# A change to a kernel

A Trainium2 kernel in raw Bass. Each change is traced through the code before it is run; then its result is given, and at the end why.

## The inputs

From the reference program:

~~~python
D_MODEL = 2048
BATCH = 1
SEQ = 256
DEPTH = 1
CHUNK = 64
N_MIXERS = 2
N_RWKV = (DEPTH + N_MIXERS - 1) // N_MIXERS
N_MAMBA = DEPTH // N_MIXERS
RWKV_HEAD = 64
RWKV_HEADS = D_MODEL // RWKV_HEAD
LORA_DECAY = 96
LORA_ICLR = 96
LORA_VALUE = 64
LORA_GATE = 256
GN_EPS = 64e-5
SSM_INNER = 2 * D_MODEL
SSM_HEAD = 64
SSM_HEADS = SSM_INNER // SSM_HEAD
SSM_GROUPS = 8
SSM_HPG = SSM_HEADS // SSM_GROUPS
SSM_STATE = 128
SSM_CONV = 4
SSM_BC = SSM_GROUPS * SSM_STATE
SSM_CONV_DIM = SSM_INNER + 2 * SSM_BC
SSM_PROJ = SSM_INNER + SSM_CONV_DIM + SSM_HEADS
FFN_HIDDEN = 5504
FFN_CONV = 3
RMS_EPS = 1e-6
N_MOD = 6
ATTN_WIDTH = D_MODEL // 2
HEAD_DIM = 64
N_Q_HEADS = ATTN_WIDTH // HEAD_DIM
N_KV_HEADS = 2
GROUP = N_Q_HEADS // N_KV_HEADS
KV_WIDTH = N_KV_HEADS * HEAD_DIM
WINDOW = 128
BLOCK = 128
RNN_WIDTH = D_MODEL - ATTN_WIDTH
RNN_HEAD_DIM = 128
N_RNN_HEADS = RNN_WIDTH // RNN_HEAD_DIM
MIX_WIDTH = ATTN_WIDTH + RNN_WIDTH
D_FF = 4 * D_MODEL
EPS = 1e-6
def setup_inputs(seed=0):
    out = dict(first_inputs(seed))
    for name, value in second_inputs(seed + 1).items():
        if name != "x":
            out[name + "_2"] = value
    return out
def setup_inputs(seed=0):
    import zlib
    import numpy as np
    out = dict(_drawn_inputs(seed))
    spreads = {}
    factors = {'rwkv_w1': 3.418,
     'rwkv_w2': 3.391,
     'rwkv_a0': 2.79,
     'rwkv_ln_b': 8.0,
     'ffn_conv_b': 8.0,
     'rnn_lb_logits_2': 8.0,
     'rnn_norm_gain_2': 2.827,
     'attn_sinks_2': 2.728,
     'attn_out_gain_2': 3.177}
    for name, (base, spread) in spreads.items():
        noise = np.random.default_rng([zlib.crc32(name.encode()), seed]).standard_normal(out[name].shape)
        drawn = base * np.exp(spread * noise) if base else spread * noise
        out[name] = jnp.asarray(drawn.astype(out[name].dtype))
    for name, factor in factors.items():
        out[name] = (out[name] * factor).astype(out[name].dtype)
    return out
~~~

## The kernel

This version passes the check below. Parts that the changes do not touch are left out, as marked.

~~~python
from contextlib import ExitStack
import numpy as np
import concourse.bass as bass
from concourse import mybir
ALU = mybir.AluOpType
ACT = mybir.ActivationFunctionType
AX = mybir.AxisListType.X
F32 = mybir.dt.float32
FR = mybir.dt.float32r
U32 = mybir.dt.uint32
P = 128
T = 256
D = 2048
ND = D // P
# ... lines 15 to 19 left out
NU = DFF // P
KAPPA = float(np.exp(-0.5))
# ... lines 22 to 27 stand in the diff
    ("norm_ffn_pre", 16), ("norm_ffn_post", 16), ("rwkv_mu", 96), ("rwkv_w0", 16), ("rwkv_a0", 16),
    ("rwkv_k_k", 16), ("rwkv_k_a", 16), ("rwkv_r_k", 16), ("rwkv_ln_w", 16), ("rwkv_ln_b", 16),
# ... lines 30 to 36 left out
    at, out = 0, {}
# ... lines 38 to 41 left out
VOFF, NVEC = offsets(VEC_FIELDS)
# ... lines 43 to 49 left out
        self.sem, self.n = sem, len(names)
# ... lines 51 to 61 left out
        self.groups, self.tile0 = groups, tile0
        self.first, self.end = groups[0][0]["number"], groups[-1][-1]["number"] + 1
# ... lines 64 to 68 left out
def two_blocks(nc, A):
    ctx = ExitStack()
    with ctx:
        def sem(name):
            return ctx.enter_context(nc.semaphore("s_" + name))
        def sb(stack, name, shape, dt=F32):
            return stack.enter_context(nc.sbuf_tensor(name, shape, dt))
        numbers = [0]
# ... lines 77 to 83 stand in the diff
                    for kc in range(8)]
        tiles_planned = [0]
# ... lines 86 to 106 left out
        def flat(gm):
            return [c for chunks in gm.groups for c in chunks]
        wr, wo_ = A["rwkv_w_rkv"], A["rwkv_w_o"][0]
        quads = [[(4 * g, 4)] for g in range(4)]
        g_r, g_k, g_v = (plan_gemm(wr[0, i], quads, list(range(ND))) for i in range(3))
# ... lines 112 to 132 left out
        g_p = plan_gemm(A["w_in_2"][0], segs, list(range(ND)))
        g_o2 = plan_gemm(A["w_out_2"][0], quads, list(range(ND)))
        g_m = []
        for q in range(4):
            segs = [[(i, 4)] for i in range(16 * q, 16 * q + 16, 4)]
            f1 = plan_gemm(A["w_up_2"][0], segs, list(range(ND)))
            g_m.append((f1, plan_gemm(A["w_down_2"][0], quads, list(range(16 * q, 16 * q + 16)))))
# ... lines 140 to 148 stand in the diff
        for n, c in enumerate(flat(g_o)):
            stream += [c]
        for n, c in enumerate([c for f1, f2 in g_f for c in flat(f1) + flat(f2)]):
            stream += [c] + ([rest.pop(0)] if rest and n % 6 == 5 else [])
        stream += flat(g_p)
        end_p = len(stream)
        stream += flat(g_o2)
        for f1, f2 in g_m:
            stream += flat(f1) + flat(f2)
        end_m = len(stream)
        place = {c["number"]: i for i, c in enumerate(stream) if c["kind"] == "w"}
# ... lines 160 to 166 stand in the diff
        s_first, s_x0, s_l1 = sem("first"), sem("x0"), sem("l1")
# ... lines 168 to 173 stand in the diff
        s_sq, s_sqmm, s_ms, s_rt, s_rc, s_bc, s_rst = (
            sem("sq"), sem("sqmm"), sem("ms"), sem("rt"), sem("rc"), sem("bc"), sem("rst"))
        s_nm, s_h, s_pad, s_sh, s_mix, s_lora, s_lo = (
            sem("nm"), sem("h"), sem("pad"), sem("sh"), sem("mix"), sem("lora"), sem("lo"))
        s_xh, s_xl = sem("xh"), sem("xl")
# ... lines 179 to 194 left out
        zV = Steps(sem("zV"), "mean var rec nrm add out".split())
# ... lines 196 to 207 left out
                   + [x for n in range(MASKED) for x in (f"L{n}_0", f"L{n}_1", f"e{n + 2}", f"q{n + 2}", f"k{n + 2}")]
                   + "q7 k7 og0 og1 og2 og3 rs rc fin0 fin1 fin2 fin3".split())
# ... lines 210 to 215 stand in the diff
                for ch in chunks:
                    if ch is chunks[-1]:
                        chunk_done[ch["number"]] = (s_tile, gm.base[g] + ch["width"] // P)
# ... lines 219 to 221 left out
        X = sb(ctx, "X", [P, ND, T])
        V = sb(ctx, "V", [P, NVEC])
        C = sb(ctx, "C", [P, NCST])
        MOD = sb(ctx, "MOD", [P, 96])
        BT = sb(ctx, "BT", [P, 96])
        SC = sb(ctx, "SC", [P, 16])
        GA = sb(ctx, "GA", [P, 16])
        GB = sb(ctx, "GB", [P, 16])
        OMKA = sb(ctx, "OMKA", [P, 16])
        STA = sb(ctx, "STA", [P, P])
        NV = sb(ctx, "NV", [P, 2])
        RST = sb(ctx, "RST", [P, T])
        MX = sb(ctx, "MX", [P, 4, T])
        XX = sb(ctx, "XX", [P, 3, T])
        R = sb(ctx, "R", [P, ND, T])
        pair_wt = ctx.enter_context(nc.psum_tensor("ps01", [P, 2, 512], F32))
        pair_q = ctx.enter_context(nc.psum_tensor("ps23", [P, 2, 512], F32))
        banks = [pair_wt[:, 0, :], pair_wt[:, 1, :], pair_q[:, 0, :], pair_q[:, 1, :]]
        pair_yu = ctx.enter_context(nc.psum_tensor("ps45", [P, 2, 512], F32))
        banks += [pair_yu[:, 0, :], pair_yu[:, 1, :]]
        banks += [ctx.enter_context(nc.psum_tensor(f"ps{i}", [P, 512], F32)) for i in range(6, 8)]
        RAW, ACC, WH, WL = {}, {}, {}, {}
# ... lines 244 to 251 left out
        HV = sb(st_a, "HV", [P, ND, T + 1])
        TH = sb(st_a, "TH", [96, T])
        AL = sb(st_a, "AL", [96, T])
        SG = sb(st_a, "SG", [P, 2, T])
# ... lines 256 to 266 stand in the diff
        st_r.close()
        st_raw.close()
        st_s = ExitStack()
# ... lines 270 to 317 left out
        sb(st_g, "clear_of_e", [P, 2576])
        weight_rings(st_g, "d")
# ... lines 320 to 325 stand in the diff
        VT = flat_r[:, 2560:2816].rearrange("p (n m) -> p n m", n=2)
        DIST = flat_r[:, 2816:3072]
        SM = flat_r[:, 3072:3200].rearrange("p (h n) -> p h n", h=16)
# ... lines 329 to 331 left out
        def vec(name, j=0, n=None):
            at, size = VOFF[name]
            return V[:, at + j:at + j + (size - j if n is None else n)]
# ... lines 335 to 337 left out
        ident, ones, blk = cst("ident"), cst("ones"), cst("blk")
# ... lines 339 to 348 left out
        def xa(k):
# ... lines 350 to 368 left out
        def barrier(e, tally, counted=True):
            if counted:
# ... lines 371 to 382 stand in the diff
        xx_done += [(s_sqmm, 2 * ND + j + 1) for j in range(ND)]
        mx_done += [(s_xn, ND + j // 2 * 2 + 2) for j in range(ND)]
        xx_done += [(s_sqmm, 3 * ND + j + 1) for j in range(ND)]
        xx_done += [(s_sqmm, 4 * ND + j + 1) for j in range(ND)]
        mx_done += [(s_h, ND + j + 1) for j in range(8)]
        xx_done += [(s_sqmm, 5 * ND + j + 1) for j in range(8)]
        mx_done += [(s_xn, 2 * ND + j // 2 * 2 + 2) for j in range(ND)]
        xx_done += [(s_sqmm, 5 * ND + 8 + j + 1) for j in range(ND)]
# ... lines 391 to 409 stand in the diff
        READER = {"z": (aA, "s1"), "a": (aA, "a1"), "n": (aV, "max"), "nb": (aV, "kkn"), "bt0": (aA, "bkt0"),
                  "bt1": (aA, "bkt1"), "g0": (aV, "gm0"), "g1": (aV, "gm1"), "g2": (aV, "gm2"), "g3": (aV, "gm3"),
# ... lines 412 to 479 left out
        b_banks = o_banks + [banks[7][:, :]]
        f_uses = []
        for (a, a_end), (f1, f2) in zip(thirds, g_f):
# ... lines 483 to 489 stand in the diff
        def acc_of(tag, piece):
            return ACC[tag][:, 0 if tag == "b" else piece % 2, :]
        slot_of, landed, seen = [], [], [0] * RAWN
# ... lines 493 to 498 left out
        def sync_program(sp):
            for tag, lo, hi, free in ring_of:
                if free:
                    sp.wait_ge(*free)
                for i in range(lo, hi):
# ... lines 504 to 510 stand in the diff
                        sp.dma_start(dst(RAW[tag], slot_of[i]), src).then_inc(s_raw[slot_of[i]], 16)
            for q in range(4):
                sp.wait_ge(s_xn, 3 * ND + 4 * q + 4)
                sp.dma_start(A["out"][:, 4 * q:4 * q + 4, :], X[:, 4 * q:4 * q + 4, :]).then_inc(s_out, 16)
            sp.wait_ge(s_out, 64)
        def tensor_program(pe):
            tally = Tally()
            at = [0]
            last7 = [None]
# ... lines 520 to 532 stand in the diff
                                           ones[:, 0:1], start=True, stop=True)
                        mm.then_inc(s_adamm, 1)
                        last7[0] = (s_mod, piece + 1)
            def walk(number):
                walk_to(place[number] + 1)
            def stat(stage, j, n):
                if j == 0:
                    take7()
                pe.wait_ge(s_sq, sq_at[stage] + j + 1)
                i = (xx_at[stage] + j) % 3
                for t in range(2):
                    mm = pe.matmul(banks[7][:, t:t + 1], XX[:, i, t * P:(t + 1) * P], ones[:, 0:1],
                                   start=(j == 0 and t == 0), stop=(j == n - 1), skip_group_check=True)
                mm.then_inc(s_sqmm, 1)
            def over_rows(stage):
                pe.wait_ge(s_rc, rms_no[stage] + 1)
                for t in range(2):
                    mm = pe.matmul(banks[7][:, t * P:(t + 1) * P], NV[:, t:t + 1].to_broadcast([P, P]), ident,
                                   start=True, stop=True)
                mm.then_inc(s_bc, 1)
                last7[0] = (s_rst, rms_no[stage] + 1)
            def rms(stage, n, first=0):
                for j in range(first, n):
                    stat(stage, j, n)
                over_rows(stage)
            def stat_behind(stage):
                def hook(g, ci, half):
# ... lines 560 to 562 left out
            def rows_in_second(stage):
                def hook(g, ci, half):
# ... lines 565 to 567 left out
            def gemm(gm, acts, ready, limit, stage=None, hook=None):
                for g, chunks in enumerate(gm.groups):
                    nt = n_tiles(gm, g)
                    for ci, ch in enumerate(chunks):
                        walk(min(ch["number"] + 2, limit - 1))
                        tag = tag_of(place[ch["number"]])
                        w, width = ch["number"] % WN, ch["width"]
                        pe.wait_ge(s_wl, ch["number"] + 1)
                        for kk_, k in enumerate(ch["ks"]):
                            if g == 0:
                                if stage:
                                    stat(stage, k, ND)
                                pe.wait_ge(*ready(k))
                            for t in range(nt):
                                i = gm.base[g] + t
                                if k == 0 and tile_before[i] is not None:
                                    pe.wait_ge(s_ev, tile_before[i] + 1)
                                o = kk_ * width + t * P
                                bank = banks[tile_bank[i]]
                                pe.matmul(bank[:, :], WH[tag][:, w, o:o + P], acts(k), start=(k == 0), stop=False)
                                last = k == chunks[-1]["ks"][-1]
                                mm = pe.matmul(bank[:, 0:T], WL[tag][:, w, o:o + P], acts(k)[:, 0:T],
                                               start=False, stop=last)
                                if last:
                                    mm.then_inc(s_tile, 1)
                            if hook and kk_ == 1 and len(ch["ks"]) == 4:
                                hook(g, ci, 0)
                        if ch is not chunks[-1]:
                            mm.then_inc(s_used, 1)
                        if hook:
                            hook(g, ci, 1)
# ... lines 599 to 614 left out
            def side(r):
                b = r + 1 if r < 7 else None
                e = r - 2 if r > 1 else None
                if b is not None:
# ... lines 619 to 621 left out
                    bank = take("a", b, "z")
# ... lines 623 to 626 left out
                    bank = take("a", b, "a")
# ... lines 628 to 644 left out
                    over_heads(take("a", b, "nb"), NS).then_inc(aP.sem, 1)
                yield
# ... lines 647 to 653 stand in the diff
                    mm.then_inc(s_adamm, 1)
# ... lines 655 to 659 left out
                if b is not None:
                    pe.wait_ge(*aV(b, "bk"))
                    for gg in range(2):
                        bank = take("a", b, f"bt{gg}")
# ... lines 664 to 668 left out
                    for gg in range(2):
                        bank = [take("a", b, f"g{2 * gg + h}") for h in range(2)]
# ... lines 671 to 678 left out
                if e is not None:
                    pe.wait_ge(s_lw1, 16 * e + 16)
                    bank = take("e", e, "g")
# ... lines 682 to 841 left out
            def hgrn():
# ... lines 843 to 882 left out
                for step in range(5):
                    if step < 4:
                        bank = o_banks[step % 3]
# ... lines 886 to 901 left out
            def beside_o2():
                behind = stat_behind("o2")
                def hook(g, ci, half):
# ... lines 905 to 912 left out
                    if g == 0 and ci == 3 and half:
                        pe.wait_ge(*gV(0, "fin3"))
                        last7[0] = gV(0, "fin3")
# ... lines 916 to 939 stand in the diff
                weave(stage_t(r) if r < 8 else None, stage_s(r - 1) if 0 < r < 9 else None, side(r))
            at[0] = end_s
            barrier(pe, tally)
# ... lines 943 to 947 left out
            for f1, f2 in g_f:
                gemm(f1, xb, lambda k: (s_xl, split_at["f"] + k + 1), lim)
                gemm(f2, fa, lambda k, done=done: (s_fl, done + k + 1), lim,
                     hook=stat_behind("f2") if f2 is g_f[-1][1] else None)
# ... lines 952 to 958 left out
            for f1, f2 in g_m:
                first, final = f1 is g_m[0][0], f2 is g_m[-1][1]
                gemm(f1, xd, lambda k: (s_xl, split_at["m"] + k + 1), lim, stage="m" if first else None,
                     hook=rows_in_second("m") if first else None)
                gemm(f2, fb, lambda k, done=done: (s_fl, done + k + 1), lim,
                     hook=stat_behind("m2") if final else None)
                done += 16
            rms("m2", ND, 12)
        def scalar_program(act):
            tally = Tally()
            at = [0]
            def walk(number):
                while at[0] <= place[number]:
                    i = at[0]
                    item = stream[i]
                    at[0] += 1
                    if item["kind"] == "w":
                        n, size, tag = item["number"], item["size"], tag_of(i)
                        act.wait_ge(*landed[i])
                        if n >= WN:
                            act.wait_ge(*chunk_done[n - WN])
                        act.activation(WH[tag][:, n % WN, 0:size], RAW[tag][:, slot_of[i], 0:size],
                                       ACT.Copy).then_inc(s_wh, 1)
# ... lines 982 to 995 left out
            def rms(stage, tiles, ready):
                for j, src in enumerate(tiles):
                    act.wait_ge(*ready(j))
                    square(stage, j, src)
                root(stage)
# ... lines 1001 to 1005 left out
            def squared_behind(stage, gm, n_pg):
                def hook(g, ci, ch):
# ... lines 1008 to 1021 left out
            def gemm(gm, limit, evac, hook=None, evac_first=()):
                for g, chunks in enumerate(gm.groups):
                    for ci, ch in enumerate(chunks):
                        walk(min(ch["number"] + 2, limit - 1))
                        last = ch is chunks[-1]
                        if last and g in evac_first:
                            evac(gm, g)
                        if hook:
                            hook(g, ci, ch)
                        if last and g not in evac_first:
                            evac(gm, g)
            def evac_to(dst):
                def evac(gm, g):
                    for t in range(n_tiles(gm, g)):
                        i = gm.base[g] + t
                        act.wait_ge(s_tile, i + 1)
                        act.activation(dst(gm, g, t), banks[tile_bank[i]][:, 0:T], ACT.Copy).then_inc(s_evh, 1)
                return evac
# ... lines 1040 to 1051 stand in the diff
                    for j in range(4 * ci, 4 * ci + 4):
                        xa_hi(which, j)
                return hook
            def prenorm(stage, dst, scale, bias):
                for j in range(ND):
                    i = (mx_at[stage] + j) % 4
                    act.wait_ge(s_nm, nm_at[stage] + j + 1)
# ... lines 1059 to 1061 left out
                    act.activation(dst(j)[:, 0:T], MX[:, i, :], ACT.Copy).then_inc(s_xh, 1)
# ... lines 1063 to 1294 left out
            act.dma_start(V[:, :], A["vecs"]).then_inc(s_first, 16)
            act.dma_start(C[:, :], A["csts"]).then_inc(s_first, 16)
            act.dma_start(X[:, :, :], A["x"]).then_inc(s_x0, 16)
# ... lines 1298 to 1318 stand in the diff
            gemm(g_v, g_v.end, evac_to(to_v))
            barrier(act, tally)
# ... lines 1321 to 1323 left out
            barrier(act, tally)
            lim = g_p.end
            for j in range(ND):
                act.activation(XB[:, j, 0:T], R[:, j, :], ACT.Copy).then_inc(s_xh, 1)
# ... lines 1328 to 1334 stand in the diff
            for f1, f2 in g_f:
                for g, chunks in enumerate(f1.groups):
# ... lines 1337 to 1340 left out
                    for t in range(2 * nt):
# ... lines 1342 to 1345 left out
                        act.activation(UT[:, u, 2:T + 2], banks[tile_bank[i]][:, 0:T], ACT.Copy).then_inc(s_evh, 1)
                    if n_val:
                        act.wait_ge(s_fl, n_val)
                    for t in range(2 * nt):
# ... lines 1350 to 1352 left out
                        act.activation(CVR[:, u, :], UT[:, u, 2:T + 2], ACT.Identity,
                                       scale=V[:, cwo + 172 + tile:cwo + 172 + tile + 1],
# ... lines 1355 to 1384 left out
            for f1, f2 in g_m:
                for g, chunks in enumerate(f1.groups):
# ... lines 1387 to 1398 left out
                    for t in range(4):
                        act.wait_ge(s_y0, n_um + t + 1)
                        act.activation(FB[:, 4 * g + t, 0:T], UM[:, (n_um + t) % 4, :], ACT.Copy).then_inc(s_fh, 1)
# ... lines 1402 to 1406 left out
        def vector_program(dve):
            tally = Tally()
            at = [0]
            unread = []
            def ada_finish():
# ... lines 1412 to 1419 stand in the diff
                j = 2 * kc + k
# ... lines 1421 to 1427 stand in the diff
                    if piece > 1:
                        dve.wait_ge(s_adamm, piece if tag == "b" else piece - 1)
                    dve.tensor_scalar(acc, src, SC[:, j:j + 1], None, ALU.mult).then_inc(s_ada, 1)
            def walk_to(end):
                while at[0] < end:
                    i = at[0]
                    item, slot, tag = stream[i], slot_of[i], tag_of(i)
                    at[0] += 1
                    if i % 2:
                        ada_finish()
                    if item["kind"] == "w":
                        n, size = item["number"], item["size"]
                        dve.wait_ge(s_wh, n + 1)
                        dve.tensor_tensor(WL[tag][:, n % WN, 0:size], RAW[tag][:, slot, 0:size],
# ... lines 1442 to 1448 stand in the diff
            def walk(number):
                walk_to(place[number] + 1)
            def root_mean(stage, n):
                ada_finish()
                dve.wait_ge(s_sqmm, sq_at[stage] + n_sq[stage])
                dve.tensor_scalar(NV[:, :], banks[7][:, 0:2], 1.0 / n, 1e-6, ALU.mult, ALU.add).then_inc(s_ms, 1)
            def root_inverse(stage):
                dve.wait_ge(s_rt, rms_no[stage] + 1)
                dve.reciprocal(NV[:, :], NV[:, :]).then_inc(s_rc, 1)
# ... lines 1458 to 1460 left out
            def rms(stage, n):
                root(stage, n)
                dve.wait_ge(s_rst, rms_no[stage] + 1)
# ... lines 1464 to 1468 left out
            def gemm(gm, limit, evac, hook=None, evac_first=()):
                for g, chunks in enumerate(gm.groups):
                    for ci, ch in enumerate(chunks):
                        last = ch is chunks[-1]
                        if last and g in evac_first:
                            evac(gm, g)
                        walk(min(ch["number"] + 2, limit - 1))
                        if hook:
                            hook(g, ci)
                        if last and g not in evac_first:
                            evac(gm, g)
            def evac_to(dst):
                def evac(gm, g):
                    for t in range(n_tiles(gm, g)):
                        i, d = gm.base[g] + t, dst(gm, g, t)
                        dve.wait_ge(s_evh, tally.up("evh"))
                        dve.tensor_tensor(d, banks[tile_bank[i]][:, T:2 * T], d, ALU.add).then_inc(s_ev, 1)
                return evac
            def accumulate(gm, g):
                for t in range(n_tiles(gm, g)):
                    i, d = gm.base[g] + t, to_r(gm, g, t)
                    dve.wait_ge(s_tile, i + 1)
# ... lines 1491 to 1510 stand in the diff
                        if j < 4 * ci + 4:
                            xa_mix(which, j)
# ... lines 1513 to 1515 left out
            def residual(stage, lo=None, first=None):
                rms(stage, D)
                for jj in range(8 + (2 if lo else 1)):
                    u = mx_at[stage] + 2 * jj
                    if jj < 8:
                        dve.wait_ge(*mx_done[u - 3])
                        dve.wait_ge(s_rs, xn_at[stage] + 2 * jj + 2)
                        dve.tensor_tensor(MX[:, u % 4:u % 4 + 2, :], R[:, 2 * jj:2 * jj + 2, :],
                                          RST[:, None, :].to_broadcast([P, 2, T]), ALU.mult).then_inc(s_pm, 1)
# ... lines 1525 to 1883 left out
            def normed(j):
                u = mx_at["at"] + j
                dve.wait_ge(*mx_done[u - 4])
                dve.tensor_tensor(MX[:, u % 4, :], PJ[:, j, :], RST[:, :], ALU.mult).then_inc(s_nm, 1)
            n_sq = {"x": 16, "o": 16, "f": 16, "f2": 16, "p": 16, "at": 8, "o2": 16, "m": 16, "m2": 16}
            dve.wait_ge(s_first, 32)
            dve.tensor_tensor(BT[:, :], vec("ada_b"), vec("ada_table"), ALU.add).then_inc(s_bt, 1)
# ... lines 1891 to 1921 stand in the diff
            ada_finish()
            barrier(dve, tally)
# ... lines 1924 to 1929 left out
            barrier(dve, tally)
            lim = g_p.end
            split_all("o", xb)
            dve.wait_ge(s_mod, 6)
            gates(vec("norm_mix_post"), MOD[:, 32:48])
            gemm(g_o, lim, evac_to(to_r))
# ... lines 1936 to 1942 stand in the diff
            for f1, f2 in g_f:
                for g, chunks in enumerate(f1.groups):
# ... lines 1945 to 1948 left out
                    for t in range(2 * nt):
                        i, u = f1.base[g] + t, (n_ut + t) % 4
                        dve.wait_ge(s_evh, tally.up("evh"))
                        dve.tensor_tensor(UT[:, u, 2:T + 2], banks[tile_bank[i]][:, T:2 * T], UT[:, u, 2:T + 2],
                                          ALU.add).then_inc(s_ev, 1)
# ... lines 1954 to 2024 left out
        def gpsimd_program(pool):
            tally = Tally()
            def shifted(stage, j):
                u = xx_at[stage] + j
                pool.wait_ge(s_h, j + 1)
                if u >= 3:
                    pool.wait_ge(*xx_done[u - 3])
                pool.tensor_tensor(XX[:, u % 3, :], HV[:, j, 0:T], HV[:, j, 1:T + 1],
                                   ALU.subtract).then_inc(s_sh, 1)
# ... lines 2034 to 2040 left out
            def side(r):
                b = r + 1 if r < 7 else None
                e = r - 2 if r > 1 else None
                if b is not None:
# ... lines 2045 to 2051 left out
                    pool.tensor_tensor(b2(kp), K[:, j0:j0 + 2, :], b2(kp), ALU.mult).then_inc(aG.sem, 1)
# ... lines 2053 to 2058 left out
                    pool.wait_ge(*aG(b, "zu0"))
                    pool.memset(UV[0:64, :, 1, :], 0.0).then_inc(aG.sem, 1)
# ... lines 2061 to 2074 stand in the diff
            barrier(pool, tally)
            pool.dma_start(M64, A["m64"][:, 0:T]).then_inc(s_m64, 16)
# ... lines 2077 to 2080 left out
            barrier(pool, tally)
            pool.memset(UT[:, :, 0:2], 0.0).then_inc(s_utz, 1)
            pool.wait_ge(s_xn, 2 * ND)
            pool.dma_start(DIST, A["dist"]).then_inc(s_di, 16)
            pool.dma_start(MK, A["hmask"]).then_inc(s_mk, 16)
# ... lines 2086 to 2104 left out
        at, n = COFF[name]
# ... lines 2106 to 2154 left out
    A = {n: nc.dram_tensor(f"in_{n}", a.shape, mybir.dt.from_np(a.dtype), kind="ExternalInput").ap()
         for n, a in arrays.items()}
# ... lines 2157 to 2161 left out
~~~

## The check

Each version is built for the chip and then run in the instruction-level simulator with its race detector on. The run must end, and the outputs must be finite and agree with the reference within bounds. A version can fail by a data race, a semaphore race, a deadlock, NaN or inf, wrong values, a read of memory that it has not written, or a refusal by the build. The simulator fills memory that was never written with NaN and refuses most reads of bytes that still belong to an earlier tile.

## Change 1, to the kernel above

~~~diff
--- before.py
+++ after.py
@@ -22,6 +22,9 @@
 RAWN = 4
 DEPTH = {"a": 4, "s": 2, "b": 4, "d": 4}
 WN = 3
+ADA_BLOCK = (0, 2, 1, 3) + tuple(range(4, 12))
+ADA_BANK = (0, 1, 4) + (7,) * 9
+EARLY = 32
 MASKED = 5
 VEC_FIELDS = [
     ("c", 16), ("ada_b", 96), ("ada_table", 96), ("norm_mix_pre", 16), ("norm_mix_post", 16),
@@ -77,7 +80,8 @@
         pieces = [0]
         def plan_ada(piece):
             def cols(kc):
-                return A["ada_w"][kc * 256:(kc + 1) * 256, piece * 1024:(piece + 1) * 1024].rearrange(
+                col = ADA_BLOCK[piece] * 1024
+                return A["ada_w"][kc * 256:(kc + 1) * 256, col:col + 1024].rearrange(
                     "(j p) n -> p j n", p=P)
             return [{"kind": "ada", "piece": piece, "kc": kc, "number": 8 * piece + kc,
                      "parts": [(lambda R_, s: R_[:, s, :].rearrange("p (j n) -> p j n", j=2), cols(kc))]}
@@ -140,9 +144,11 @@
         stream = []
         for piece in range(4):
             stream += plan_ada(piece)
+        stream[30:30] = flat(g_r)[1:2]
+        stream[28:28] = flat(g_r)[0:1]
         rest = [x for piece in range(4, 12) for x in plan_ada(piece)]
         for n, c in enumerate(flat(g_r) + flat(g_k) + flat(g_v)):
-            stream += [c] + ([rest.pop(0)] if n % 16 in (3, 5, 7, 9, 11) or n == 45 else [])
+            stream += [c] * (n > 1) + ([rest.pop(0)] if n % 16 in (3, 5, 7, 9, 11) or n == 45 else [])
         end_r = len(stream)
         stream += [rest.pop(0) for _ in range(32)]
         end_s = len(stream)
@@ -160,7 +166,7 @@
         tile_bank, tile_before, in_bank = [], [], {}
         for gm in [g_r, g_k, g_v, g_o] + [x for p in g_f for x in p] + [g_p, g_o2] + [x for p in g_m for x in p]:
             for i in range(gm.tile0, gm.tile_end):
-                b = (i - gm.tile0) % 6 if gm is g_p else i % 7
+                b = (i - gm.tile0) % {g_p: 6, g_r: 5}.get(gm, 7)
                 tile_bank.append(b)
                 tile_before.append(in_bank.get(b))
                 in_bank[b] = i
@@ -168,6 +174,7 @@
         s_raw = [sem(f"raw{i}") for i in range(RAWN)]
         s_wh, s_wl, s_used, s_tile = sem("wh"), sem("wl"), sem("used"), sem("tile")
         s_evh, s_acc, s_ev = sem("evh"), sem("acc"), sem("ev")
+        s_adp = sem("adp")
         s_ada, s_adamm, s_mod = sem("ada"), sem("adamm"), sem("mod")
         s_bar = sem("bar")
         s_sc, s_bt, s_ga, s_gb = sem("sc"), sem("bt"), sem("ga"), sem("gb")
@@ -210,6 +217,10 @@
         hP = Steps(sem("hP"), "sc tr av".split())
         hA = Steps(sem("hA"), "ex pr pt".split())
         hV = Steps(sem("hV"), "ss mx nm dn rc".split())
+        def ada_half_no(number, k):
+            return number + 1 if number < EARLY else EARLY + 2 * (number - EARLY) + k + 1
+        def ada_done(number):
+            return ada_half_no(number, 1)
         chunk_done, n_used = {}, 0
         for gm in [g_r, g_k, g_v, g_o] + [x for p in g_f for x in p] + [g_p, g_o2] + [x for p in g_m for x in p]:
             for g, chunks in enumerate(gm.groups):
@@ -256,11 +267,6 @@
         K = sb(st_a, "K", [P, ND, T])
         st_raw = ExitStack()
         raw_ring(st_raw, "a")
-        st_l = ExitStack()
-        LW1 = sb(st_l, "LW1", [P, ND, 96])
-        LA1 = sb(st_l, "LA1", [P, ND, 96])
-        LG1 = sb(st_l, "LG1", [P, ND, 256])
-        st_l.close()
         st_r = ExitStack()
         XA = sb(st_r, "XA", [P, ND, 2 * T], FR)
         weight_rings(st_r, "a")
@@ -320,6 +326,9 @@
         raw_ring(st_g, "d")
         st_g.close()
         flat_r = R[:, :, :].rearrange("p k t -> p (k t)")
+        LW1 = flat_r[:, 1024:2560].rearrange("p (j n) -> p j n", j=ND)
+        LA1 = flat_r[:, 2560:4096].rearrange("p (j n) -> p j n", j=ND)
+        LG1 = K[:, :, :]
         KD = R[:, 0:4, :].rearrange("p (g h) t -> p g h t", g=2)
         SS = flat_r[:, 1024:1792].rearrange("p (s n) -> p s n", s=2)
         PT = flat_r[:, 1792:2560].rearrange("p (s n) -> p s n", s=2)
@@ -371,12 +380,18 @@
                 e.drain().then_inc(s_bar, 1)
             e.wait_ge(s_bar, 4 * tally.up("bar"))
         mx_done, xx_done = [], []
-        mx_done += [(s_h, j + 1) for j in range(ND)]
+        mx_place = {}
         xx_done += [(s_sqmm, j + 1) for j in range(ND)]
-        mx_done += [(s_lora, i + 1) for i in range(3 * ND)]
-        xx_done += [(s_mix, 3 * j + 3) for j in range(ND)]
-        mx_done += [(s_xl, i + 1) for i in range(3 * ND)]
-        xx_done += [(s_mix, 3 * ND + i + 1) for i in range(3 * ND)]
+        for j in range(-2, ND):
+            if j + 2 < ND:
+                mx_place["x", j + 2] = len(mx_done)
+                mx_done.append((s_h, j + 3))
+            if j >= 0:
+                mx_place["r", j] = len(mx_done)
+                mx_done.append((s_xl, j + 1))
+        xx_done += [(s_mix, 4 * j + 4) for j in range(ND)]
+        mx_done += [(s_xl, ND + i + 1) for i in range(2 * ND)]
+        xx_done += [(s_mix, 4 * ND + i + 1) for i in range(2 * ND)]
         mx_done += [(s_xn, j // 2 * 2 + 2) for j in range(ND)]
         xx_done += [(s_sqmm, ND + j + 1) for j in range(ND)]
         mx_done += [(s_xl, 4 * ND + j + 1) for j in range(ND)]
@@ -391,19 +406,23 @@
         xx_done += [(s_sqmm, 6 * ND + 8 + j + 1) for j in range(ND)]
         mx_done += [(s_xn, 3 * ND + j // 2 * 2 + 2) for j in range(ND)]
         xx_done += [(s_sqmm, 7 * ND + 8 + j + 1) for j in range(ND)]
-        mx_at = {"x": 0, "lora": 16, "r": 64, "k": 80, "v": 96, "o": 112, "f": 128, "f2": 144,
-                 "at": 160, "o2": 168, "m2": 184}
-        xx_at = {"x": 0, "lora": 16, "r": 32, "k": 48, "v": 64, "o": 80, "f": 96, "f2": 112, "p": 128,
-                 "at": 144, "o2": 152, "m": 168, "m2": 184}
+        mx_at = {"k": 32, "v": 48, "o": 64, "f": 80, "f2": 96, "at": 112, "o2": 120, "m2": 136}
+        xx_at = {"x": 0, "r": 16, "k": 32, "v": 48, "o": 64, "f": 80, "f2": 96, "p": 112, "at": 128, "o2": 136,
+                 "m": 152, "m2": 168}
         sq_at = {"x": 0, "o": 16, "f": 32, "f2": 48, "p": 64, "at": 80, "o2": 88, "m": 104, "m2": 120}
         rms_no = {"x": 0, "o": 1, "f": 2, "f2": 3, "p": 4, "at": 5, "o2": 6, "m": 7, "m2": 8}
         split_at = {"r": 0, "k": 16, "v": 32, "o": 48, "f": 64, "p": 80, "o2": 96, "m": 112}
-        mix_at = {"lora": 0, "r": 48, "k": 64, "v": 80}
-        shift_at = {"lora": 0, "r": 16, "k": 32, "v": 48}
+        shift_at = {"r": 0, "k": 16, "v": 32}
         nm_at = {"x": 0, "f": 16, "at": 32}
         xn_at = {"o": 0, "f2": 16, "o2": 32, "m2": 48}
         pm_at = {"o": 0, "f2": 8, "o2": 16, "m2": 24}
         cols_of = {"r": 0, "k": 1, "v": 2}
+        def mx_no(stage, j):
+            return mx_place[stage, j] if (stage, j) in mx_place else mx_at[stage] + j
+        def mix_no(which, j):
+            return 4 * j + 4 if which == "r" else {"k": 64, "v": 80}[which] + j + 1
+        WINDOW = [18, 20, 22, 24, 26, 28, 31, 34]
+        LORA_BEHIND = {(0, 1): (8,), (1, 0): (9,), (1, 1): (10,), (2, 0): (11, 12), (2, 1): (13, 14), (3, 0): (15,)}
         ROUND = [("a", "z"), ("a", "a"), ("e", "m1"), ("a", "n"), ("e", "v"), ("a", "nb"), ("p", "w"), ("e", "vb"), ("a", "bt0"),
                  ("a", "bt1"), ("a", "g0"), ("a", "g1"), ("a", "g2"), ("a", "g3"), ("e", "g"), ("a", "bb"),
                  ("a", "bv")]
@@ -483,7 +502,7 @@
             for g, chunks in enumerate(f1.groups):
                 i0 = a + 2 * g
                 f_uses.append((i0, min(2, a_end - i0)))
-        ring_of = [("a", 0, end_r, None), ("s", end_r, end_s, (s_bar, 8)), ("b", end_s, end_p, (s_bar, 12)),
+        ring_of = [("a", 0, end_r, None), ("s", end_r, end_s, (s_bar, 4)), ("b", end_s, end_p, (s_bar, 8)),
                    ("d", end_p, end_m, (s_tile, g_p.tile_end))]
         def tag_of(i):
             return next(tag for tag, lo, hi, _ in ring_of if lo <= i < hi)
@@ -504,7 +523,9 @@
                     if i >= lo + DEPTH[tag]:
                         old = stream[i - DEPTH[tag]]
                         if old["kind"] == "ada":
-                            sp.wait_ge(s_ada, 2 * old["number"] + 2)
+                            sp.wait_ge(s_ada, ada_done(old["number"]))
+                            if old["number"] < EARLY:
+                                sp.wait_ge(s_adp, old["number"] + 1)
                         else:
                             sp.wait_ge(s_wl, old["number"] + 1)
                     for dst, src in stream[i]["parts"]:
@@ -520,13 +541,44 @@
             def take7():
                 if last7[0] is not None:
                     pe.wait_ge(*last7[0])
+            def early_half(i):
+                item, acc = stream[i], acc_of("a", stream[i]["piece"])
+                piece, kc = item["piece"], item["kc"]
+                bank = banks[ADA_BANK[piece]]
+                if piece == 3 and kc == 0:
+                    take7()
+                pe.wait_ge(*landed[i])
+                for m in range(8):
+                    mm = pe.matmul(bank[:, m:m + 1], RAW["a"][:, slot_of[i], 1024 + m * P:1024 + (m + 1) * P],
+                                   SC[:, 2 * kc + 1:2 * kc + 2], start=(kc == 0 and m == 0), stop=False,
+                                   skip_group_check=True)
+                mm.then_inc(s_adp, 1)
+                if kc == 7:
+                    pe.wait_ge(s_ada, ada_done(item["number"]))
+                    for m in range(8):
+                        mm = pe.matmul(bank[:, m:m + 1], acc[:, m * P:(m + 1) * P], ones[:, 0:1], start=False,
+                                       stop=True, skip_group_check=True)
+                    mm.then_inc(s_adamm, 1)
+                    if piece == 3:
+                        last7[0] = (s_mod, 4)
+            def low_rank(j):
+                for which, lw, outs in ((0, LW1, [(5, 0, 0, 96)]), (1, LA1, [(5, T, 0, 96)]),
+                                        (2, LG1, [(6, 0, 0, P), (6, T, P, P)])):
+                    n = 3 * j + which
+                    pe.wait_ge(s_mix, 4 * j + which + 1)
+                    for b, z, o, m in outs:
+                        mm = pe.matmul(banks[b][0:m, z:z + T], lw[:, j, o:o + m], R[:, n % 4, :],
+                                       start=(j == 0 and z == 0), stop=(j == ND - 1), skip_group_check=True)
+                    mm.then_inc(s_lora, 1)
             def walk_to(end):
                 while at[0] < end:
                     item, tag = stream[at[0]], tag_of(at[0])
                     at[0] += 1
-                    if item["kind"] == "ada" and item["kc"] == 7:
+                    if item["kind"] == "ada" and item["number"] < EARLY:
+                        early_half(at[0] - 1)
+                    elif item["kind"] == "ada" and item["kc"] == 7:
                         piece = item["piece"]
-                        pe.wait_ge(s_ada, 16 * piece + 16)
+                        pe.wait_ge(s_ada, ada_done(item["number"]))
                         take7()
                         for m in range(8):
                             mm = pe.matmul(banks[7][:, m:m + 1], acc_of(tag, piece)[:, m * P:(m + 1) * P],
@@ -647,7 +699,7 @@
                 if r in (2, 4, 6, 8):
                     piece = 5 + r // 2
                     bank = take("p", r, "w")
-                    pe.wait_ge(s_ada, 16 * piece + 16)
+                    pe.wait_ge(s_ada, ada_done(8 * piece + 7))
                     for m in range(8):
                         mm = pe.matmul(bank[:, m:m + 1], ACC["s"][:, piece % 2, m * P:(m + 1) * P], ones[:, 0:1],
                                        start=True, stop=True)
@@ -916,24 +968,29 @@
                     behind(g, ci, half)
                 return hook
             pe.wait_ge(s_first, 32)
-            rms("x", ND)
-            walk_to(32)
+            pe.wait_ge(s_sc, 1)
+            walk_to(3)
+            for j in range(ND):
+                stat("x", j, ND)
+                if j % 2:
+                    walk_to(4 + j // 2)
+            walk_to(12)
+            over_rows("x")
+            walk_to(16)
             pe.wait_ge(s_l1, 48)
-            for j in range(ND):
-                for which, lw, outs in ((0, LW1, [(0, 0, 96)]), (1, LA1, [(1, 0, 96)]),
-                                        (2, LG1, [(2, 0, P), (3, P, P)])):
-                    n = 3 * j + which
-                    pe.wait_ge(s_mix, n + 1)
-                    i = (mx_at["lora"] + n) % 4
-                    for b, o, m in outs:
-                        mm = pe.matmul(banks[b][0:m, 0:T], lw[:, j, o:o + m], MX[:, i, :], start=(j == 0),
-                                       stop=(j == ND - 1))
-                    mm.then_inc(s_lora, 1)
-            barrier(pe, tally)
-            walk(0)
-            walk(2)
+            for j in range(8):
+                walk_to(WINDOW[j])
+                low_rank(j)
+            pe.wait_ge(s_mod, 3)
+            def beside_r(g, ci, half):
+                if g == 0:
+                    for j in LORA_BEHIND.get((ci, half), ()):
+                        low_rank(j)
             for gm, which in ((g_r, "r"), (g_k, "k"), (g_v, "v")):
-                gemm(gm, xa, lambda k, which=which: (s_xl, split_at[which] + k + 1), g_v.end)
+                if gm is g_k:
+                    pe.wait_ge(s_lo, 1)
+                gemm(gm, xa, lambda k, which=which: (s_xl, split_at[which] + k + 1), g_v.end,
+                     hook=beside_r if gm is g_r else None)
             barrier(pe, tally)
             weave(side(-1))
             for r in range(10):
@@ -1040,12 +1097,16 @@
             def no_evac(gm, g):
                 pass
             def xa_hi(which, j):
-                n = mix_at[which] + j
-                u = mx_at[which] + j
-                act.wait_ge(s_mix, n + 1)
-                act.activation(XA[:, j, 0:T], MX[:, u % 4, :], ACT.Copy).then_inc(s_xh, 1)
+                act.wait_ge(s_mix, mix_no(which, j))
+                act.activation(XA[:, j, 0:T], MX[:, mx_no(which, j) % 4, :], ACT.Copy).then_inc(s_xh, 1)
             def mix_hook(which):
                 def hook(g, ci, ch):
+                    if which == "k" and g == 1 and ci == 0:
+                        act.wait_ge(s_lora, 3 * ND)
+                        act.activation(TH[:, :], banks[5][0:96, 0:T], ACT.Tanh)
+                        act.activation(SG[:, 0, :], banks[6][:, 0:T], ACT.Sigmoid)
+                        act.activation(SG[:, 1, :], banks[6][:, T:2 * T], ACT.Sigmoid)
+                        act.activation(AL[:, :], banks[5][0:96, T:2 * T], ACT.Copy).then_inc(s_lo, 1)
                     if g < 3:
                         return
                     act.wait_ge(*chunk_done[ch["number"]])
@@ -1298,21 +1359,26 @@
             act.wait_ge(s_first, 32)
             act.activation(SC[:, :], vec("c"), ACT.Silu).then_inc(s_sc, 1)
             rms("x", [X[:, j, :] for j in range(ND)], lambda j: (s_x0, 16))
-            act.wait_ge(s_gb, 1)
-            for j in range(ND):
+            def h_tile(j):
+                act.wait_ge(s_gb, 1 + j // 8)
                 act.wait_ge(s_nm, nm_at["x"] + j + 1)
-                act.activation(HV[:, j, 1:T + 1], MX[:, (mx_at["x"] + j) % 4, :], ACT.Identity, scale=GA[:, j:j + 1],
+                act.activation(HV[:, j, 1:T + 1], MX[:, mx_no("x", j) % 4, :], ACT.Identity, scale=GA[:, j:j + 1],
                                bias=MOD[:, j:j + 1]).then_inc(s_h, 1)
-            act.wait_ge(s_lora, 48)
-            act.activation(TH[:, :], banks[0][0:96, 0:T], ACT.Tanh)
-            act.activation(SG[:, 0, :], banks[2][:, 0:T], ACT.Sigmoid)
-            act.activation(SG[:, 1, :], banks[3][:, 0:T], ACT.Sigmoid)
-            act.activation(AL[:, :], banks[1][0:96, 0:T], ACT.Copy)
-            barrier(act, tally)
-            walk(0)
-            for j in range(ND):
-                if j in (5, 10):
-                    walk(j // 5)
+            h_tile(0)
+            h_tile(1)
+            for j in range(6):
+                h_tile(j + 2)
+                xa_hi("r", j)
+            for j in (6, 7):
+                walk(j - 6)
+                xa_hi("r", j)
+            h_tile(8)
+            h_tile(9)
+            for j in range(8, ND):
+                if j in (10, 13):
+                    walk(2 + j // 13)
+                if j < ND - 2:
+                    h_tile(j + 2)
                 xa_hi("r", j)
             gemm(g_r, g_v.end, evac_to(to_r), mix_hook("k"), evac_first=(3,))
             gemm(g_k, g_v.end, evac_to(to_k), mix_hook("v"), evac_first=(3,))
@@ -1328,7 +1394,7 @@
             gemm(g_o, lim, evac_to(to_r), squared_behind("o", g_o, 1))
             residual("o", g_o, 1)
             rms("f", [X[:, j, :] for j in range(ND)], lambda j: (s_xn, xn_at["o"] + j // 2 * 2 + 2))
-            act.wait_ge(s_gb, 2)
+            act.wait_ge(s_gb, 3)
             prenorm("f", xb, lambda j: GA[:, j:j + 1], lambda j: MOD[:, 48 + j:48 + j + 1])
             n_ut, n_val, group, f2_end = 0, 0, 0, None
             act.wait_ge(s_utz, 1)
@@ -1412,8 +1478,9 @@
                 while unread:
                     piece = unread.pop(0)
                     dve.wait_ge(s_adamm, piece + 1)
-                    dve.tensor_tensor(MOD[:, 8 * piece:8 * piece + 8], banks[7][:, 0:8],
-                                      BT[:, 8 * piece:8 * piece + 8], ALU.add).then_inc(s_mod, 1)
+                    o = 8 * ADA_BLOCK[piece]
+                    dve.tensor_tensor(MOD[:, o:o + 8], banks[ADA_BANK[piece]][:, 0:8], BT[:, o:o + 8],
+                                      ALU.add).then_inc(s_mod, 1)
             def ada_half(i, k):
                 tag, piece, kc = tag_of(i), stream[i]["piece"], stream[i]["kc"]
                 acc = acc_of(tag, piece)
@@ -1421,7 +1488,7 @@
                 src = RAW[tag][:, slot_of[i], k * 1024:(k + 1) * 1024]
                 dve.wait_ge(*landed[i])
                 if j:
-                    dve.wait_ge(s_ada, 16 * piece + j)
+                    dve.wait_ge(s_ada, ada_half_no(stream[i]["number"], k) - 1)
                     dve.scalar_tensor_tensor(out=acc, in0=src, scalar=SC[:, j:j + 1], in1=acc, op0=ALU.mult,
                                              op1=ALU.add).then_inc(s_ada, 1)
                 else:
@@ -1442,7 +1509,7 @@
                                           WH[tag][:, n % WN, 0:size].bitcast(F32), ALU.subtract).then_inc(s_wl, 1)
                     else:
                         piece, kc = item["piece"], item["kc"]
-                        for k in range(2):
+                        for k in range(1 if item["number"] < EARLY else 2):
                             ada_half(i, k)
                         if kc == 7:
                             unread.append(piece)
@@ -1491,20 +1558,45 @@
                     dve.tensor_tensor(d, banks[tile_bank[i]][:, 0:T], d, ALU.add).then_inc(s_acc, 1)
                     dve.wait_ge(s_acc, tally.up("acc"))
                     dve.tensor_tensor(d, banks[tile_bank[i]][:, T:2 * T], d, ALU.add).then_inc(s_ev, 1)
-            def mixed(stage, n, j, which, xu):
-                u = mx_at[stage] + n
+            def mixed(dst, j, which, xu):
                 col = VOFF["rwkv_mu"][0] + 16 * which + j
-                if u >= 4:
-                    dve.wait_ge(*mx_done[u - 4])
-                dve.scalar_tensor_tensor(out=MX[:, u % 4, :], in0=XX[:, xu % 3, :], scalar=V[:, col:col + 1],
+                dve.scalar_tensor_tensor(out=dst, in0=XX[:, xu % 3, :], scalar=V[:, col:col + 1],
                                          in1=HV[:, j, 1:T + 1], op0=ALU.mult, op1=ALU.add).then_inc(s_mix, 1)
             def xa_mix(which, j):
                 dve.wait_ge(s_sh, shift_at[which] + j + 1)
-                mixed(which, j, j, cols_of[which], xx_at[which] + j)
+                u = mx_no(which, j)
+                if u >= 4:
+                    dve.wait_ge(*mx_done[u - 4])
+                mixed(MX[:, u % 4, :], j, cols_of[which], xx_at[which] + j)
             def xa_lo(which, j):
                 dve.wait_ge(s_xh, split_at[which] + j + 1)
-                dve.tensor_tensor(XA[:, j, T:2 * T], MX[:, (mx_at[which] + j) % 4, :],
+                dve.tensor_tensor(XA[:, j, T:2 * T], MX[:, mx_no(which, j) % 4, :],
                                   XA[:, j, 0:T].bitcast(F32), ALU.subtract).then_inc(s_xl, 1)
+            def x_normed(j):
+                u = mx_no("x", j)
+                if u >= 4:
+                    dve.wait_ge(*mx_done[u - 4])
+                dve.tensor_tensor(MX[:, u % 4, :], X[:, j, :], RST[:, :], ALU.mult).then_inc(s_nm, 1)
+            def first_mixes(j):
+                if j + 2 < ND:
+                    x_normed(j + 2)
+                dve.wait_ge(s_sh, shift_at["r"] + j + 1)
+                for i in range(3):
+                    n = 3 * j + i
+                    if n == 0:
+                        dve.wait_ge(s_l1, 48)
+                    if n > 3:
+                        dve.wait_ge(s_lora, n - 3)
+                    mixed(R[:, n % 4, :], j, 3 + i, xx_at["r"] + j)
+                xa_mix("r", j)
+                if j:
+                    xa_lo("r", j - 1)
+            def first_gain(half):
+                z = slice(8 * half, 8 * half + 8)
+                dve.wait_ge(s_mod, 2 * half + 2)
+                dve.tensor_scalar(GA[:, z], MOD[:, 16 + 8 * half:24 + 8 * half], 1.0, None, ALU.add).then_inc(s_ga, 1)
+                dve.wait_ge(s_ga, half + 1)
+                dve.tensor_tensor(GA[:, z], GA[:, z], vec("norm_mix_pre", 8 * half, 8), ALU.mult).then_inc(s_gb, 1)
             def mix_hook(which):
                 def hook(g, ci):
                     for j in range(4 * ci, 4 * ci + 5) if g == 3 else []:
@@ -1891,31 +1983,26 @@
             dve.tensor_scalar(OMKA[:, :], vec("rwkv_k_a"), -1.0, 1.0, ALU.mult, ALU.add)
             dve.wait_ge(s_bt, 1)
             dve.wait_ge(s_sc, 1)
-            rms("x", D)
-            walk_to(32)
+            walk_to(12)
+            root_mean("x", D)
+            walk_to(13)
+            root_inverse("x")
+            walk_to(17)
             ada_finish()
-            dve.wait_ge(s_mod, 4)
-            dve.tensor_scalar(GA[:, :], MOD[:, 16:32], 1.0, None, ALU.add).then_inc(s_ga, 1)
-            dve.wait_ge(s_ga, 1)
-            dve.tensor_tensor(GA[:, :], GA[:, :], vec("norm_mix_pre"), ALU.mult).then_inc(s_gb, 1)
-            for j in range(ND):
-                u = mx_at["x"] + j
-                if u >= 4:
-                    dve.wait_ge(*mx_done[u - 4])
-                dve.tensor_tensor(MX[:, u % 4, :], X[:, j, :], RST[:, :], ALU.mult).then_inc(s_nm, 1)
-            for j in range(ND):
-                dve.wait_ge(s_sh, j + 1)
-                for i in range(3):
-                    mixed("lora", 3 * j + i, j, 3 + i, xx_at["lora"] + j)
-            barrier(dve, tally)
-            walk(0)
-            for j in range(ND + 1):
-                if j in (5, 10):
-                    walk(j // 5)
-                if j < ND:
-                    xa_mix("r", j)
-                if j:
-                    xa_lo("r", j - 1)
+            first_gain(0)
+            dve.wait_ge(s_rst, rms_no["x"] + 1)
+            x_normed(0)
+            x_normed(1)
+            for j in range(8):
+                walk_to(WINDOW[j])
+                first_mixes(j)
+            ada_finish()
+            first_gain(1)
+            for j in range(8, ND):
+                if j in (10, 13):
+                    walk(2 + j // 13)
+                first_mixes(j)
+            xa_lo("r", ND - 1)
             gemm(g_r, g_v.end, evac_to(to_r), mix_hook("k"), evac_first=(3,))
             gemm(g_k, g_v.end, evac_to(to_k), mix_hook("v"), evac_first=(3,))
             gemm(g_v, g_v.end, evac_to(to_v))
@@ -1936,7 +2023,7 @@
             residual("o")
             dve.wait_ge(s_mod, 10)
             dve.tensor_scalar(GA[:, :], MOD[:, 64:80], 1.0, None, ALU.add).then_inc(s_ga, 1)
-            dve.wait_ge(s_ga, 2)
+            dve.wait_ge(s_ga, 3)
             dve.tensor_tensor(GA[:, :], GA[:, :], vec("norm_ffn_pre"), ALU.mult).then_inc(s_gb, 1)
             prenorm("f", xb)
             n_ut, n_val, group = 0, 0, 0
@@ -2061,14 +2148,11 @@
                 if e is not None and e < 7:
                     pool.wait_ge(*zP(e, "g"))
                     load_g(e + 1)
-            pool.dma_start(LW1[:, :, :], A["rwkv_w1"][0].rearrange("(j p) n -> p j n", p=P)).then_inc(s_l1, 16)
-            pool.dma_start(LA1[:, :, :], A["rwkv_a1"][0].rearrange("(j p) n -> p j n", p=P)).then_inc(s_l1, 16)
-            pool.dma_start(LG1[:, :, :], A["rwkv_g1"][0].rearrange("(j p) n -> p j n", p=P)).then_inc(s_l1, 16)
+            pool.dma_start(LW1, A["rwkv_w1"][0].rearrange("(j p) n -> p j n", p=P)).then_inc(s_l1, 16)
+            pool.dma_start(LA1, A["rwkv_a1"][0].rearrange("(j p) n -> p j n", p=P)).then_inc(s_l1, 16)
+            pool.dma_start(LG1, A["rwkv_g1"][0].rearrange("(j p) n -> p j n", p=P)).then_inc(s_l1, 16)
             pool.memset(HV[:, :, 0:1], 0.0).then_inc(s_pad, 1)
             pool.wait_ge(s_pad, 1)
-            for j in range(ND):
-                shifted("lora", j)
-            barrier(pool, tally)
             for stage in ("r", "k", "v"):
                 for j in range(ND):
                     shifted(stage, j)
~~~

### Trace

1. The hunks, in order.
- Constants: `ADA_BLOCK`, `ADA_BANK`, `EARLY = 32`; `plan_ada` reads permuted column blocks.
- Stream: g_r chunks 0 and 1 go in among the first 32 ada items.
- `tile_bank`: g_r modulo 5, g_p modulo 6, the rest `(i - gm.tile0) % 7` instead of `i % 7`.
- New `s_adp`, `ada_half_no`, `ada_done`.
- LW1 and LA1 move to R floats 1024:4096, LG1 to K.
- MX, XX and `s_mix` numbering; `ring_of` waits of 4 and 8.
- SP, PE, ACT, DVE and Pool start-up rewritten; one barrier removed on each of four engines; an increment of `s_lo` and a wait on it added.

2. Stream. Inserting at 30 and then at 28 gives c0 at index 28, ada28 and ada29 at 29 and 30, c1 at 31, ada30 and ada31 at 32 and 33. `[c] * (n > 1)` puts c2 at 34, c3 at 35, ada32 at 36. `WINDOW` ends at 34, which matches.

3. Ada counts. Early items give one `s_ada` each: item 5 waits `ada_half_no - 1` = 5. Item 32 gives 33 and 34, and its second half waits for 33. `ada_done(32)` = 34. Later waits use `ada_done`. SP frees an early slot only after both `s_ada` and `s_adp`, so both readers of RAW are covered.

4. Ada arithmetic. DVE does k=0 with SC column 2kc; PE does floats 1024:2048 with column 2kc+1. Only kc=0, m=0 has `start`. The Trainium skill (PSUM page) says it clears the bits of the whole bank, so m=1..7 overwrite and later kc add. The final `acc`-by-ones matmuls add. Blocks 0,2,1,3 go to MOD 0:8, 16:24, 8:16, 24:32. `first_gain(0)` waits `s_mod` 2 and reads 16:24; `first_gain(1)` waits 4 and reads 24:32. ACT's `s_gb` waits of 1, 2 and later 3 match.

5. PSUM ownership. Can g_r overwrite an unread ada result? Pieces 0, 1, 2 use banks 0, 1, 4, and `pe.wait_ge(s_mod, 3)` precedes g_r. Piece 3 uses bank 7 after `take7()`, which waits for `s_rst` 1; its `last7` is (s_mod, 4). Low-rank products use banks 5 and 6, while g_r uses 0..4. In bank 5 the first LW1 matmul clears three quadrants and LA1 at column 256 has the same 96 rows; in bank 6 both outputs have 128. The starts are right. g_k reaches banks 5 and 6 with no `tile_before`, but PE first waits `s_lo` 1, attached to the last of ACT's four reads. ACT is strict FIFO by the Trainium skill's TensorE page.

6. R and K aliasing. 1024+1536=2560 and 2560+1536=4096, so both weights fit R exactly; the mix ring holds floats 0:1024. Could a g_r evacuation overwrite a live operand? `low_rank(15)` runs at ci=3, half 0, before the last k of group 0, and evacuation waits `s_tile`. The TensorE page says matmuls complete in program order. R tiles 4 onward are written by later groups and K by g_k. Ring reuse: n=4 waits `s_lora` 1, n=47 waits 44. The DMAs are waited at 48 by PE and DVE. No race appears here.

7. MX. Order is x0,x1,x2,r0,x3,r1,...; x(j+2) is at 2j+2, r(j) at 2j+3 up to r13, then r14=30 and r15=31. x3 (u=4) waits `s_h` 1; r3 (u=9) waits `s_xl` 2, produced in `first_mixes(2)`. r14 waits mx_done[26], x14, `s_h` 15; r15 waits `s_xl` 13. k starts at 32 and waits `s_h` 16. Later bases all fall by 48, a multiple of 4.

8. XX and `s_mix`. r(j) frees at 4j+4, as four mixes read it. k starts at 64, v at 80. Pool's u=16 waits xx_done[13]; u=22 waits r3's 16. Low rank waits 4j+1..4j+3. These agree.

9. Start-up liveness. DVE `walk_to(12)` meets `ada_finish` at i=9, needing `s_adamm` 1; PE reaches item 7 after stat 9, which needs ACT squares only. `root_mean` needs `s_sqmm` 16, which PE gives before `over_rows`. PE item 15 needs `s_ada` 16, which DVE supplies within `walk_to(17)`. No cycle here.

10. Window. At j=4, DVE's i=25 needs `s_adamm` 3; PE does item 23 at j=3. At j=6, DVE needs `s_wh` 1; ACT does `walk(0)` after `xa_hi("r",5)`, whose mix exists. At j=7, `s_wh` 2 follows `xa_hi("r",6)`. Item 32 needs `s_wl` 1, already given. `ada_finish` then needs `s_adamm` 4, and PE's j=7 walk needs only `s_ada` 32. For j=8, `x_normed(10)` waits `s_h` 9; ACT has `s_nm` 9 and `s_gb` 2.

11. Low rank beside g_r. DVE j=9, n=28 waits `s_lora` 25, which `low_rank(8)` gives after chunk 0, whose `s_xl` 4 is ready. At j=10 both sides walk chunk 2. At j=13 ACT waits `s_used` 1, given after chunk 0. `low_rank(12)` needs DVE j=12, which needs `s_lora` 35 from `low_rank(11)`, issued just before. `low_rank(14)` needs 41 from `low_rank(13)`=40..42. Last: j=15 waits 44 of 43..45, and k=14, 15 then get `s_xl` 15, 16. It drains.

12. GEMM transitions. g_r groups use banks 0123, 4012, 3401, 2340; tile 5 waits `s_ev` 1. g_k's tile 16 waits `s_ev` 16, and group 3 is evacuated before the following walk by `evac_first=(3,)`. PE's walk to chunk 17 has no ada between 16 and 17. The `s_lo` wait is met because ACT's reads run at g_r g=1, ci=0.

13. Barriers. Each of four engines loses one; the former 8 and 12 become 4 and 8. Space: the `st_l` buffers were closed before XA was opened, so nothing grows.

14. Does the new modulo 7 disturb `o_banks`? `tile_before` is built once over all the GEMMs, from the new bank numbers. The HGRN work before and beside g_o2 uses `o_banks`, whose definition is left out, as is the tile count of g_p; whether bank choices agree cannot be told. Any other use of `s_lo` is also unseen.

15. Weighing: no printed line leads to a fault. The riskiest new access is the low-rank ring in R, read by PE and then overwritten by g_r evacuation; PE order under `s_tile` closes it, and `s_lo` closes banks 5 and 6. The remaining doubt is the shifted g_o2 banks. The forecast is a pass.

Verdict before the run: it passes the check (chance of passing: 76 in 100).

### Result

The version passed the check. It also gave the right result on a Trainium2 chip.

## Why change 1 passed

A near version deadlocked:

~~~text
DeadlockException: Deadlock detected!
simulate(): machine quiescent with 42 timeline(s) still parked — deadlock:
  core 0 I-10381: parked on SemWait { wait: SyncWait { sync_type: semaphore, id: 131, ant_name: Some("s_h"), wait_mode: sem_ge_imm, wait_value: Some(4), wait_reg: None }, receive_overhead_ns: 8 }
  core 0 I-10915: parked on SemWait { wait: SyncWait { sync_type: semaphore, id: 134, ant_name: Some("s_mix"), wait_mode: sem_ge_imm, wait_value: Some(5), wait_reg: None }, receive_overhead_ns: 29 }
[cut]
~~~

From that version to this one:

~~~diff
--- before.py
+++ after.py
@@ -1566,5 +1566,6 @@
                 dve.wait_ge(s_sh, shift_at[which] + j + 1)
                 u = mx_no(which, j)
-                dve.wait_ge(*mx_done[u - 4])
+                if u >= 4:
+                    dve.wait_ge(*mx_done[u - 4])
                 mixed(MX[:, u % 4, :], j, cols_of[which], xx_at[which] + j)
             def xa_lo(which, j):
~~~

The new numbering could most easily have broken at the first mix. `mx_place` gives x0, x1, x2 and r0 the places 0, 1, 2 and 3, so `xa_mix("r", 0)` has `u` = 3 and no earlier user of its MX slot. `if u >= 4:` in `xa_mix` keeps it from waiting.

Without that guard, `mx_done[u - 4]` is `mx_done[-1]`. Python takes the last entry, `(s_xn, 3*ND + 15//2*2 + 2)`, which is `s_xn` at 64, an amount reached only at the end of the kernel. The Vector queue would stop there with `s_mix` at 3.

The near version's message fits, though it does not print this wait. `s_mix` 5 is likely `low_rank(1)` on the Tensor engine, waiting for `4 * j + which + 1`. ACT has issued `h_tile(0)` to `h_tile(2)` and then needs `s_mix` 4 in `xa_hi("r", 0)`, so `s_h` stays at 3. The wait on `s_h` 4 is likely Pool's `shifted("r", 3)`.

With the guard, r0 is mixed, `s_mix` reaches 4 and the chain moves on. From place 4 the index is never negative: x3 waits for x0, and r1, at place 5, waits for x1. The rule comes from the code and from Python's negative indexing.

The trace in hindsight. The forecast was right. Steps 7 and 9 to 11 carried it, with the MX places and the start-up liveness: r3 at 9 waits for `s_xl` 2, r14 at 30 for `s_h` 15, r15 at 31 for `s_xl` 13, and these recount. Step 7 tried x3 as the first MX reuse and passed over r0 at place 3, the one mix whose index would be -1, so the guard that the near version lacked was never named. Step 14 rested on left-out lines, the `o_banks` definition and other uses of `s_lo`. The pass settles that doubt for the simulator, and the correct chip result agrees with it.

To carry over. When a change renumbers a ring whose reuse waits come from a Python list, compute the index for every user below the ring's depth, because an unguarded negative index silently picks a wait from the end of the kernel.
